# A change to a kernel

A Trainium2 kernel in Tile. Each change is traced through the code before it is run; then its result is given, and at the end why.

## The inputs

From the reference program:

~~~python
D_MODEL = 1024
BATCH = 1
SEQ = 256
DEPTH = 1
ATTN_HEADS = 6
ATTN_HEAD_DIM = 64
ATTN_WIDTH = ATTN_HEADS * ATTN_HEAD_DIM
MOBA_BLOCK = 256
MOBA_TOPK = 3
MOBA_QUERY_CHUNK = 64
SSD_HEADS = 6
SSD_HEAD_DIM = 64
SSD_WIDTH = SSD_HEADS * SSD_HEAD_DIM
SSD_GROUPS = 2
SSD_STATE = 128
SSD_CONV = 4
SSD_CHUNK = 128
XBC_WIDTH = SSD_WIDTH + 2 * SSD_GROUPS * SSD_STATE
POOL_WINDOWS = (2, 4, 8, 16)
POOL_GROUPS = len(POOL_WINDOWS)
POOL_GROUP_DIM = 64
POOL_WIDTH = POOL_GROUPS * POOL_GROUP_DIM
MIX_WIDTH = ATTN_WIDTH + SSD_WIDTH + POOL_WIDTH
IN_PROJ_WIDTH = 3 * ATTN_WIDTH + SSD_WIDTH + XBC_WIDTH + SSD_HEADS + POOL_WIDTH
FFN_HIDDEN = ((8 * D_MODEL // 3 + 255) // 256) * 256
NORM_EPS = 1e-6
NEG_INF = -1e30
CTX_LEN = 256
GRID_W = 64
N_HEADS = 8
HEAD_DIM = 64
D_ATTN = N_HEADS * 2 * HEAD_DIM
D_HYENA = D_MODEL
SHORT_CONV = 3
FILTER_EMB = 33
FILTER_ORDER = 64
DECAY_TARGET = 1e-2
FAST_DECAY_PCT = 0.3
SLOW_DECAY_PCT = 1.5
D_FF = 2816
ROPE_THETA = 10000.0
def setup_inputs(seed=0):
    out = dict(first_inputs(seed))
    for name, value in second_inputs(seed + 1).items():
        if name != "x":
            out[name + "_2"] = value
    return out
def setup_inputs(seed=0):
    import zlib
    import numpy as np
    out = dict(_drawn_inputs(seed))
    spreads = {}
    factors = {'conv_b': 3.688,
     'b_ada_2': 3.528,
     'norm_g_2': 4.758,
     'hy_conv_b_2': 8.0,
     'filt_b1_2': 6.502,
     'filt_b2_2': 5.885,
     'filt_b3_2': 4.794,
     'filt_freq_2': 8.0,
     'lambda_k1_2': 8.0,
     'subln_g_2': 8.0}
    for name, (base, spread) in spreads.items():
        noise = np.random.default_rng([zlib.crc32(name.encode()), seed]).standard_normal(out[name].shape)
        drawn = base * np.exp(spread * noise) if base else spread * noise
        out[name] = jnp.asarray(drawn.astype(out[name].dtype))
    for name, factor in factors.items():
        out[name] = (out[name] * factor).astype(out[name].dtype)
    return out
~~~

## The kernel

This version passes the check below. Parts that the changes do not touch are left out, as marked.

~~~python
import math
from contextlib import ExitStack
import numpy as np
import concourse.bass as bass
import concourse.tile as tile
import concourse.bacc as bacc
from concourse import mybir
from concourse.bass_utils import run_bass_kernel_spmd
F32 = mybir.dt.float32
F32R = mybir.dt.float32r
I32 = mybir.dt.int32
AF = mybir.ActivationFunctionType
OP = mybir.AluOpType
AX = mybir.AxisListType
T = 256
DM = 1024
HID1 = 2816
HID2 = 2816
# ... lines 19 to 25 left out
def groups_of(npairs, per):
    out = []
    i = 0
    while i < npairs:
        n = min(per, npairs - i)
        out.append((i, n))
# ... lines 32 to 40 left out
PARAMS = Cols()
for _name, _n in (("norm_ffn", 8), ("norm_g", 48), ("b_ada", 72),
# ... lines 43 to 49 left out
def rows(v):
    v = np.asarray(v).reshape(1, -1)
    return np.broadcast_to(v, (128, v.shape[1]))
def pad128(v):
    out = np.zeros((128, 1), np.float32)
    out[:v.shape[0], 0] = v
    return out
def kblocks(w):
    k, n = w.shape
    return w.reshape(k // 128, 128, n).transpose(1, 0, 2)
def chunked(w, width=CHUNK):
    k, n = w.shape
    return np.ascontiguousarray(
        w.reshape(k // 128, 128, n // width, width).transpose(2, 1, 0, 3))
def wide(w):
    k, n = w.shape
    return np.ascontiguousarray(
        w.reshape(2, k // 256, 128, n // 512, 512).transpose(3, 0, 2, 1, 4))
def down_groups(w, groups):
    return np.concatenate([wide(w[p0 * 256:(p0 + n) * 256]).reshape(-1) for p0, n in groups])
CAT_ORDER = (4, 5, 6, 7, 3, 0, 1, 2)
GRP1 = groups_of(HID1 // 256, 4)
GRP2 = groups_of(HID2 // 256, 4)
def const_tables():
# ... lines 74 to 83 left out
    for g, w in enumerate((2, 4, 8, 16)):
# ... lines 85 to 122 left out
    lo = math.log(1e-2) / 1.5
    hi = math.log(1e-2) / 0.3
    sd = np.arange(DM - 1, dtype=f32) / f32(DM - 1)
    deltas = np.concatenate([f32(lo) * (f32(1) - sd) + f32(hi) * sd, [f32(hi)]]).astype(f32)
    arg = (-tl[:, None] * np.abs(deltas)[None, :]).astype(f32)
    dec = np.exp(arg.astype(np.float64)).astype(f32)
    t["decay"] = dec[even_odd].reshape(2, 128, DM).transpose(1, 0, 2)
    return {k: np.ascontiguousarray(v.astype(np.float32)) for k, v in t.items()}
def prep(i):
    a = {}
    g = {k: np.asarray(v) for k, v in i.items()}
    a["x"] = g["x"].reshape(2, 128, DM)
    a["ctx"] = g["ctx_2"].reshape(2, 128, DM)
    a["gmix"] = np.ascontiguousarray(cols(g["norm_mix"]))
    a["gfin"] = g["norm_final"].reshape(1, DM)
    p = {
        "norm_ffn": cols(g["norm_ffn"]),
# ... lines 140 to 161 left out
    a["w_out"] = wide(g["w_out"][0].reshape(8, 128, DM)[list(CAT_ORDER)].reshape(DM, DM))
    a["w_gu"] = chunked(g["w_gate_up"][0])
    a["w_dn"] = down_groups(g["w_down"][0], GRP1)
    a["w_ada"] = np.ascontiguousarray(g["w_ada_2"][0].T.reshape(72, 128, DM))
    for s in range(2):
        a[f"w_fi{s}"] = chunked(g["w_ff_in_2"][0, s])
        a[f"w_fo{s}"] = down_groups(g["w_ff_out_2"][0, s], GRP2)
# ... lines 169 to 175 left out
    a["fw4"] = np.ascontiguousarray(np.concatenate([g["filt_w4_2"][0][:, :DM], g["filt_w4_2"][0][:, DM:]], axis=0))
    a.update(const_tables())
    return a
def body(ctx, tc, A, out, dbg=None):
    nc = tc.nc
    V, S, P, PE = nc.vector, nc.scalar, nc.gpsimd, nc.tensor
    dbg = dbg or {}
    cst = ctx.enter_context(tc.tile_pool(name="cst", bufs=1))
    wp = ctx.enter_context(tc.tile_pool(name="wp", bufs=1))
# ... lines 185 to 188 left out
    def view(t, shape):
        n = 1
        for d_ in shape[1:]:
            n *= d_
        v = t[0:shape[0], 0:n]
        if len(shape) == 3:
            v = v.rearrange("p (a b) -> p a b", a=shape[1])
        elif len(shape) == 4:
            v = v.rearrange("p (a b c) -> p a b c", a=shape[1], b=shape[2])
        elif len(shape) == 5:
            v = v.rearrange("p (a b c d) -> p a b c d", a=shape[1], b=shape[2], c=shape[3])
        return v
    def new(pool, cap, shape, dt, name, tag, bufs):
        return view(pool.tile([128, cap], dt, name=name, tag=tag, bufs=bufs), shape)
    def s8(name, shape, dt=F32):
        return new(big, 2048, shape, dt, name, "s8", NB8)
    def t2(name, shape, dt=F32):
# ... lines 206 to 213 stand in the diff
        return new(tmp, 16, shape, F32, name, "tiny", 16)
    def mm_ps(name, shape):
        return new(psp, 512, shape, F32, name, "mm", 4)
    def sm_ps(name, shape):
        return new(psp, 512, shape, F32, name, "sm", 4)
    def show(name, ap):
        if name in dbg:
            nc.sync.dma_start(dbg[name], ap)
    def f(ap):
        return ap.bitcast(F32)
    x = s8("x", [128, 2, DM])
    ident = cst.tile([128, 128], F32, name="ident")
    prm = cst.tile([128, PARAMS.n], F32, name="prm")
    gmix = cst.tile([128, 8], F32, name="gmix")
    for tb in range(2):
# ... lines 229 to 233 left out
    def pc(name, j=0, n=1):
        o, _ = PARAMS.at[name]
        return prm[:, o + j:o + j + n]
    ones = cst.tile([128, 128], F32, name="ones")
    V.memset(ones, 1.0)
    def split(src, hi, lo, eng=None):
        S.copy(hi, src)
        (eng or V).tensor_tensor(lo, src, f(hi), op=OP.subtract)
    def chunk(src, kb, w, eng=None, parts=2, apart=False):
        raw = new(wp, 2048, [128, kb, w], F32, "raw", "raw", 3)
        h0 = (kb + 1) // 2
        halves_ = ((0, h0), (h0, kb))
        if parts == 2:
            nc.sync.dma_start(raw, src)
        else:
            for a, b in halves_:
                nc.sync.dma_start(raw[:, a:b], src[:, a:b])
        his, los = [], []
        for (a, b), eng in zip(halves_, eng if isinstance(eng, tuple) else (eng, eng)):
            if not apart:
                hi = new(wp, 1024, [128, b - a, w], F32R, "whi", "whi", 4)
                lo = new(wp, 1024, [128, b - a, w], F32R, "wlo", "wlo", 4)
            elif a == 0:
                whole = [s8("wbig", [128, kb, w], F32R) for _ in range(2)]
            if apart:
                hi, lo = (t[:, a:b] for t in whole)
            n = 2 * (b - a) // parts
            for c in range(0, b - a, n):
                split(raw[:, a + c:a + c + n], hi[:, c:c + n], lo[:, c:c + n], eng)
            his.append(hi)
            los.append(lo)
        def get(k, c0, c1):
            i, kk = (0, k) if k < h0 else (1, k - h0)
            return his[i][:, kk, c0:c1], los[i][:, kk, c0:c1]
        return get
    def flat(name, off, kb, w=CHUNK):
        src = A[name]
# ... lines 271 to 274 left out
        PE.matmul(ps, wh, xh, start=first, stop=False)
        PE.matmul(ps, wh, xl, start=False, stop=False)
        return PE.matmul(ps, wl, xh, start=False, stop=last)
    def fm_block(ps, get, c0, hh, hl, ks):
        for n, k in enumerate(ks):
            mm = mm3(ps, get(k, c0, c0 + 128), (hh(k), hl(k)), n == 0, n == len(ks) - 1)
        return mm
    def fm_pair(items, hh, hl, ks):
        for n, k in enumerate(ks):
            for ps, get, c0 in items:
                mm3(ps, get(k, c0, c0 + 128), (hh(k), hl(k)), n == 0, n == len(ks) - 1)
    def tm_block(ps, get, w, hh, hl, tb, ks):
        t0 = tb * 128
        for n, k in enumerate(ks):
            wh, wl = get(k, 0, w)
            xh, xl = hh(k)[:, t0:t0 + 128], hl(k)[:, t0:t0 + 128]
            PE.matmul(ps, xh, wh, start=n == 0, stop=False)
            PE.matmul(ps, xh, wl, start=False, stop=False)
            PE.matmul(ps, xl, wh, start=False, stop=n == len(ks) - 1)
    def wide_part(ps, get, hh, hl, tb, k0, n, first, last):
        t0 = tb * 128
        for i in range(n):
            wh, wl = get(i, 0, 512)
            xh, xl = hh(k0 + i)[:, t0:t0 + 128], hl(k0 + i)[:, t0:t0 + 128]
# ... lines 299 to 301 left out
    def kb_of(t):
        return lambda k: t[:, k, :]
    def rsqrt(y, m, n):
# ... lines 305 to 308 left out
        for _ in range(3):
# ... lines 310 to 312 left out
    def sumsq(dst, src, eng=None):
        n = src.shape[-1]
        jk = new(tmp, 512, [128, n], F32, "jq", "t2", 6) if n <= 512 else wada("jq", [128, n])
        if eng is V:
# ... lines 317 to 319 left out
    def rstd(parts, scale=None):
        k = parts.shape[1]
        m = tiny("m", [128, k])
        mh = tiny("mh", [128, k])
        y = tiny("y", [128, k])
        h = tiny("h", [128, k])
        col = [slice(j, j + 1) for j in range(k)]
        if scale is None:
            for j, c in enumerate(col):
                V.tensor_scalar(m[:, c], parts[:, j, 0:1], parts[:, j, 1:2], EPS * DM, op0=OP.add, op1=OP.add)
        else:
            for j, c in enumerate(col):
                V.tensor_scalar(m[:, c], parts[:, j, 0:1], parts[:, j, 1:2], scale[:, c], op0=OP.add, op1=OP.mult)
            for j, c in enumerate(col):
                V.tensor_scalar(m[:, c], m[:, c], scale[:, c], EPS * DM, op0=OP.mult, op1=OP.add)
        V.tensor_scalar(y.bitcast(I32), m.bitcast(I32), -0.5, 1597463007.0 + 5 * 2 ** 23, op0=OP.mult, op1=OP.add)
        V.tensor_scalar(mh, m, -0.5 / DM, None, op0=OP.mult)
        for _ in range(3):
            for c in col:
                V.scalar_tensor_tensor(h[:, c], y[:, c], y[:, c], mh[:, c], op0=OP.mult, op1=OP.mult)
            for c in col:
                V.scalar_tensor_tensor(y[:, c], h[:, c], 1.5, y[:, c], op0=OP.add, op1=OP.mult)
        return y
    def by_token(src, r, share=()):
        xn = s8("xn", [128, 2, DM])
        for tb in range(2):
            for c in range(2):
                cs = slice(c * 512, c * 512 + 512)
                if tb == 1 and c in share:
                    V.tensor_scalar(xn[:, tb, cs], src[:, tb, cs], r[tb], None, op0=OP.mult)
                else:
# ... lines 351 to 358 stand in the diff
                V.tensor_scalar(xn[:, cs], src[:, cs], r, None, op0=OP.mult)
            else:
                S.activation(xn[:, cs], src[:, cs], AF.Copy, scale=r)
        return xn
    def halves(r):
        return [r[:, tb:tb + 1] for tb in range(2)]
    def turn(src, p, ps=None, tbs=(0, 1)):
        if ps is None:
            ps = sm_ps("tr", [128, 2, T])
        for i in range(2):
            b = 2 * p + i
            for tb in tbs:
                PE.transpose(ps[:, i, tb * 128:tb * 128 + 128], src[:, tb, b * 128:b * 128 + 128], ident)
        return ps
    def scaled(ps, p, gcol, shift, hi, lo):
        if shift is None:
            for i in range(2):
                S.activation(hi(2 * p + i), ps[:, i], AF.Copy, scale=gcol(2 * p + i))
                V.scalar_tensor_tensor(lo(2 * p + i), ps[:, i], gcol(2 * p + i), f(hi(2 * p + i)),
                                       op0=OP.mult, op1=OP.subtract)
            return
        t = t2("nt", [128, 2, T])
        for i in range(2):
            b = 2 * p + i
            S.activation(t[:, i], ps[:, i], AF.Identity, bias=shift(b), scale=gcol(b))
            V.tensor_copy(hi(b), t[:, i])
            V.tensor_tensor(lo(b), t[:, i], f(hi(b)), op=OP.subtract)
# ... lines 386 to 412 stand in the diff
        nc.sync.dma_start(dst, bass.AP(tensor=grows.tensor, offset=grows.offset + i * DM, ap=[[0, 128], [1, DM]]))
    def bcast_tok(r):
        ps = sm_ps("rb", [128, T])
        for j in range(2):
            b = t1("rbc", [128, 128])
            V.tensor_copy(b, r[:, j:j + 1].to_broadcast([128, 128]))
            PE.matmul(ps[:, j * 128:j * 128 + 128], b, ident, start=True, stop=True)
        return ps
    def pair_new(nm):
        return s8(nm + "h", [128, 8, T], F32R), s8(nm + "l", [128, 8, T], F32R)
    def wada(name, shape):
        return new(tmp, DM, shape, F32, name, "wada", 3)
    hh, hl = pair_new("hx")
    K8 = list(range(8))
    HH, HL = kb_of(hh), kb_of(hl)
    get0 = chunk(A["w_in"][0], 8, 256, parts=4)
# ... lines 429 to 431 left out
    for tb in range(2):
        for c in range(2):
            sumsq(sq0[:, tb, c:c + 1], x[:, tb, c * 512:c * 512 + 512], V if tb else None)
    r0 = rstd(sq0)
# ... lines 436 to 438 left out
    cc = s8("cc", [128, 2, DM])
    mod = cst.tile([128, 72], F32, name="mod")
    modc = cst.tile([128, 40], F32, name="modc")
    def ada(j0, j1):
        for c in range(j0, j1):
            w = wada("wada", [128, DM])
            nc.sync.dma_start(w, A["w_ada"][c])
            if c < 40:
                jk = wada("jk", [128, DM])
                V.scalar_tensor_tensor(jk, w, 1.0, cc[:, 1], op0=OP.mult, op1=OP.mult, accum_out=modc[:, c:c + 1])
            V.scalar_tensor_tensor(w, w, 1.0, cc[:, 0], op0=OP.mult, op1=OP.mult, accum_out=mod[:, c:c + 1])
    kscr = nc.dram_tensor("kscr", [128, 4, DM], F32, kind="Internal").ap()
    fs = cst.tile([128, 8], F32, name="fsum")
    def hyena_filter():
# ... lines 453 to 464 left out
        for l in range(3):
# ... lines 466 to 470 left out
            V.tensor_scalar(y, ps, pc(("fb1", "fb2", "fb3")[l])[0:M_], pc("ffreq")[0:M_], op0=OP.add, op1=OP.mult)
            n = t1("fn", [M_, T])
            V.tensor_scalar(n, y, 1.0 / (2 * math.pi), MAGIC, op0=OP.mult, op1=OP.add)
            V.tensor_scalar(n, n, MAGIC, None, op0=OP.subtract)
# ... lines 475 to 481 left out
        fwt = s8("fwt", [128, 2048])
        fw4 = fwt[:, 0:DM]
        tf = fwt[:, DM:DM + 512].rearrange("p (a b) -> p a b", a=4)
# ... lines 485 to 487 left out
        for hf in range(2):
            cs = slice(hf * 512, hf * 512 + 512)
            fsd = s8("fsd", [128, 2, 2, 512])
            fab = []
            for tb in range(2):
                dec = t2("dec", [128, 512])
# ... lines 494 to 498 left out
                a = t2("fa", [128, 512])
# ... lines 500 to 504 left out
                V.tensor_tensor(fsd[:, 1, tb], a, dec, op=OP.subtract)
# ... lines 506 to 508 left out
                fab.append(a)
# ... lines 510 to 518 left out
            fsds.append(fsd)
            yield
        for hf, fsd in enumerate(fsds):
            cs = slice(hf * 512, hf * 512 + 512)
            for i in range(2):
                parts = []
                for par in (i, 1 - i):
                    ps = sm_ps("ks", [128, 512])
                    PE.matmul(ps, tf[:, 2 * par + i], fsd[:, i, par], start=True, stop=True)
                    kt = t2("kt", [128, 512])
                    S.copy(kt, ps)
                    parts.append(kt)
                ks = t2("kt", [128, 512])
                P.tensor_tensor(ks, parts[0], parts[1], op=OP.add)
                P.tensor_tensor(parts[0], parts[0], parts[1], op=OP.subtract)
                for m, k_ in enumerate((ks, parts[0])):
                    nc.sync.dma_start(kscr[:, 2 * i + m, cs], k_)
                yield
    filt = hyena_filter()
    next(filt)
    xc = s8("xc", [128, 7, T])
    qk1 = s8("qk1", [128, 6, T])
    vz1 = s8("vz1", [128, 6 * T])
    v1 = vz1[:, 0:768].rearrange("p (b c) -> p b c", b=2)
    z1 = vz1[:, 768:1536].rearrange("p (b c) -> p b c", b=3)
    plm = s8("plm", [128, 3, 2, 16 + T])
# ... lines 545 to 547 left out
    def evac_win(ps, items):
        for j, (nm, i) in enumerate(items):
            src = ps[j]
            if nm == "xbc":
# ... lines 552 to 555 left out
                S.activation(t, src, AF.Identity, bias=pc("conv_b", i), scale=pc("conv_w", 3 * 7 + i))
                for k in range(3):
                    d = 3 - k
                    V.scalar_tensor_tensor(t[:, d:], src[:, :T - d], pc("conv_w", k * 7 + i), t[:, d:],
                                           op0=OP.mult, op1=OP.add)
                S.activation(xc[:, i], t, AF.Silu)
            elif nm == "q":
                V.scalar_tensor_tensor(qk1[:, i], src, 0.125, rb0, op0=OP.mult, op1=OP.mult)
            elif nm == "k":
                V.tensor_tensor(qk1[:, 3 + i], src, rb0, op=OP.mult)
            elif nm == "p":
# ... lines 567 to 571 left out
    def win_chunk(c):
        get = chunk(A["w_in"][c], 8, 256, (None, P if c in (1,2,3,4,5,6,7,8,) else None)) if c else get0
        if c == 0:
            ps = [mm_ps("win", [128, T]) for _ in range(2)]
            fm_pair([(ps[ob], get, ob * 128) for ob in range(2)], HH, HL, K8)
        else:
            ps = mm_ps("win", [128, 2, T])
            ps = [ps[:, ob] for ob in range(2)]
            for ob in range(2):
                mm = fm_block(ps[ob], get, ob * 128, HH, HL, K8)
            win_mm[c] = mm.ins
        evac_win(ps, WIN_BLOCKS[2 * c:2 * c + 2])
    def v_chunk(nm, w):
        getv = chunk(A[nm], 8, w, (None, P))
        ps = mm_ps("p" + nm, [128, 2, w])
        for tb in range(2):
            tm_block(ps[:, tb], getv, w, HH, HL, tb, K8)
# ... lines 589 to 597 left out
    next(filt)
    win_chunk(2)
    ps = v_chunk("w_v1", 134)
    nc.sync.dma_start(tri, A["tri"])
    nc.sync.dma_start(smask, A["smask"])
    for tb in range(2):
        S.activation(v1[:, tb, 256:384], ps[:, tb, 0:128], AF.Copy, scale=r0[:, tb:tb + 1])
        V.scalar_tensor_tensor(dtr[:, tb], ps[:, tb, 128:134], r0[:, tb:tb + 1], pc("dt_bias", 0, 6),
# ... lines 606 to 614 left out
    V.tensor_scalar(den, ab, 2.0, None, op0=OP.add)
    V.reciprocal(den, den)
    V.tensor_tensor(ab, ab, den, op=OP.mult)
    s2_ = tiny("s2", [128, 2, 6])
    V.tensor_tensor(s2_, ab, ab, op=OP.mult)
# ... lines 620 to 623 left out
    V.scalar_tensor_tensor(pol, pol, 2.0, ab, op0=OP.add, op1=OP.mult)
    dt = tiny("dt", [128, 2, 6])
    V.scalar_tensor_tensor(dt, dtr, 0.0, pol, op0=OP.max, op1=OP.add)
    dta = tiny("dta", [128, 2, 6])
    V.scalar_tensor_tensor(dta, dt, -1.0, bc6(al), op0=OP.mult, op1=OP.mult)
    ps = sm_ps("acu", [128, 2, 6])
# ... lines 630 to 634 left out
    ps = sm_ps("tot", [128, 6])
    PE.matmul(ps, ones, dta[:, 0], start=True, stop=True)
    dend = tiny("dend", [128, 6])
    V.tensor_tensor(dend, ps, acum[:, 0], op=OP.subtract)
    S.activation(dend, dend, AF.Exp)
    ssb = s8("ssb", [128, 2048])
# ... lines 641 to 645 left out
        ps = sm_ps("xT", [128, 6, 64])
# ... lines 647 to 650 left out
    ps = sm_ps("bT", [128, 2, 128])
# ... lines 652 to 655 left out
    ps = sm_ps("stt", [128, 6, 64])
# ... lines 657 to 660 left out
    ps = sm_ps("G", [128, 4, 128])
# ... lines 662 to 666 left out
    def ssd_decay(h):
# ... lines 668 to 673 left out
        M = t2("M", [128, 3, 128])
        S.activation(M[:, 2], psa[:, 1], AF.Exp)
        for c in range(2):
            V.scalar_tensor_tensor(M[:, c], psa[:, c], acum[:, c, h:h + 1], smask, op0=OP.subtract, op1=OP.add)
# ... lines 678 to 682 left out
    for b in range(3):
        psy = sm_ps("psy", [128, T])
        for hh_ in range(2):
# ... lines 686 to 689 left out
            M = Ms.pop(h)
# ... lines 691 to 693 left out
        V.scalar_tensor_tensor(xc[:, b], xc[:, b], pc("d_skip", b), psy, op0=OP.mult, op1=OP.add)
    next(filt)
    win_chunk(5)
    next(filt)
    csrc = A["cc"]
    nc.sync.dma_start(cc, bass.AP(tensor=csrc.tensor, offset=csrc.offset, ap=[[0, 128], [DM, 2], [1, DM]]))
# ... lines 700 to 714 left out
    ps = sm_ps("gst", [128, 2, 2])
    for tb in range(2):
# ... lines 717 to 723 left out
    for tb in range(2):
        RB = t2("RB", [128, 2, 192])
        V.tensor_copy(RB, r[:, tb, :, None].to_broadcast([128, 2, 192]))
        rbs.append(RB.rearrange("p a b -> p (a b)"))
    for b in range(3):
        ps = sm_ps("rbg", [128, T])
        for tb in range(2):
            PE.matmul(ps[:, tb * 128:tb * 128 + 128], rbs[tb][:, b * 128:b * 128 + 128], ident, start=True, stop=True)
        t = t1("nt", [128, T])
        V.scalar_tensor_tensor(t, ys[:, b], pc("ssd_norm", b), ps, op0=OP.mult, op1=OP.mult)
        split(t, ch[:, 3 + b], cl[:, 3 + b])
    pinv = t2("pinv", [128, 2, T])
# ... lines 736 to 742 left out
    P.tensor_tensor(A0[:, :, D], pl[:, :, D], pl[:, :, sh(1)], op=OP.add)
    P.tensor_tensor(A1[64:128, 0, D], A0[64:128, 0, D], A0[64:128, 0, sh(2)], op=OP.add)
    P.tensor_tensor(A1[:, 1, D], A0[:, 1, D], A0[:, 1, sh(2)], op=OP.add)
    P.tensor_copy(A1[0:64, 0, D], A0[0:64, 0, D])
    P.tensor_tensor(A0[:, 1, D], A1[:, 1, D], A1[:, 1, sh(4)], op=OP.add)
    P.tensor_tensor(A1[64:128, 1, D], A0[64:128, 1, D], A0[64:128, 1, sh(8)], op=OP.add)
    P.tensor_copy(A1[0:64, 1, D], A0[0:64, 1, D])
    P.tensor_tensor(A1[:, :, D], A1[:, :, D], pinv, op=OP.mult)
    P.tensor_tensor(A1[:, :, D], A1[:, :, D], pl[:, :, D], op=OP.subtract)
    for b in range(2):
        ps = sm_ps("pp", [128, T])
        PE.matmul(ps, pw[:, b], A1[:, b, D], start=True, stop=True)
        S.activation(ch[:, 6 + b], ps, AF.Copy, scale=pc("pool_scale", b))
        V.scalar_tensor_tensor(cl[:, 6 + b], ps, pc("pool_scale", b), f(ch[:, 6 + b]), op0=OP.mult, op1=OP.subtract)
    for c in (6, 7, 8):
        win_chunk(c)
    ps = v_chunk("w_v0", 256)
    for tb in range(2):
        S.activation(v1[:, tb, 0:256], ps[:, tb], AF.Copy, scale=r0[:, tb:tb + 1])
    def att_soft(h):
# ... lines 763 to 767 left out
        sm = t2("sm", [128, 3, 128])
        nm = tiny("nm", [128, 2])
        ssum = tiny("ssum", [128, 2])
        for i, (c0, c1) in enumerate(((1, 3), (0, 1))):
# ... lines 772 to 776 left out
        for i, (c0, c1) in enumerate(((1, 3), (0, 1))):
# ... lines 778 to 784 left out
    for b in range(3):
        po = sm_ps("po", [128, T])
        for hh_ in range(2):
# ... lines 788 to 791 left out
            next(filt, None)
            sm = Ps.pop(h)
# ... lines 794 to 796 left out
            PT = t2("PT", [128, 3, 128])
            S.copy(PT, pt)
            PE.matmul(po[o:o + 64, :], v1[:, 0, h * 64:h * 64 + 64], PT[:, 0:2].rearrange("p a c -> p (a c)"),
                      start=True, stop=False)
            PE.matmul(po[o:o + 64, 128:256], v1[:, 1, h * 64:h * 64 + 64], PT[:, 2], start=False, stop=True)
        split(po, ch[:, b], cl[:, b])
    show("cat_h", f(ch))
    show("cat_l", f(cl))
    CH, CL = (lambda i: ch[:, CAT_ORDER[i]]), (lambda i: cl[:, CAT_ORDER[i]])
    sq1 = tiny("sq1", [128, 2, 2])
    hh, hl = pair_new("hf")
    HFH, HFL = kb_of(hh), kb_of(hl)
    wps = {(c, tb): mm_ps("wo", [128, 512]) for c in range(2) for tb in range(2)}
    for c in range(2):
        get = chunk(A["w_out"][c, 0], 4, 512, P)
# ... lines 812 to 826 stand in the diff
            d = x[:, tb, c * 512:c * 512 + 512]
            V.tensor_tensor(d, d, wps[c, tb], op=OP.add)
            sumsq(sq1[:, tb, c:c + 1], d)
# ... lines 830 to 862 stand in the diff
        ga = chunk(A[wname][p], 8, 256)
        ua = chunk(A[wname][npairs + p], 8, 256)
        pg = [mm_ps("pg", [128, 512]) for _ in range(2)]
        pu = [mm_ps("pu", [128, 512]) for _ in range(2)]
        if p == 0:
            for s_ in (1, 0):
                cs = slice(s_ * T, s_ * T + T)
                SH, SL = (lambda k: jh(k)[:, cs]), (lambda k: jl(k)[:, cs])
                for ob in range(2):
                    fm_pair([(pg[ob][:, cs], ga, ob * 128), (pu[ob][:, cs], ua, ob * 128)], SH, SL, K8)
        else:
            for ps, get in ((pg, ga), (pu, ua)):
                for ob in range(2):
                    fm_block(ps[ob], get, ob * 128, jh, jl, K8)
        for ob in range(2):
            a = new(tmp, 512, [128, 512], F32, "sg", "sg", 2)
            S.activation(a, pg[ob], AF.Silu)
            ins = V.tensor_tensor(a, a, pu[ob], op=OP.mult)
            split(a, hid[q][:, 0, ob], hid[q][:, 1, ob])
        return ins
    def piece(wdn, off, n, c, half, eng=None):
        return chunk(flat(wdn, off + (2 * c + half) * n * 128 * 512, n, 512), n, 512, eng)
    def down(wdn, off, kb, streams, first, last, tail=False, eng=None, ahead={}):
        n = kb // 2
        def load(c, half, eng=None):
            return ahead.get((c, half)) or piece(wdn, off, n, c, half, eng)
        if tail:
            (h_, l_), sink = streams[0]
            ps = {(c, tb): mm_ps("pd", [128, 512]) for c in range(2) for tb in range(2)}
            for c in range(2):
                get = load(c, 0)
                for tb in range(2):
                    wide_part(ps[c, tb], get, h_, l_, tb, 0, n, True, False)
            gets = [load(c, 1) for c in range(2)]
            for tb in range(2):
                for c in range(2):
                    wide_part(ps[c, tb], gets[c], h_, l_, tb, n, n, False, True)
                    sink(ps[c, tb], c, tb, first, last)
            return
        for c in range(2):
            ps = {(i, tb): mm_ps("pd", [128, 512]) for i in range(len(streams)) for tb in range(2)}
            for half in range(2):
                get = load(c, half, eng if c == 1 else None)
                for i, ((h_, l_), sink) in enumerate(streams):
                    for tb in range(2):
# ... lines 908 to 919 stand in the diff
            acc = (lambda k: hid[k // 4][:, (k // 2) % 2, 0, k % 2], lambda k: hid[k // 4][:, (k // 2) % 2, 1, k % 2])
            last = gi == len(groups) - 1
            if last and hook:
                hook()
            down(wdn, off, 2 * n, [(acc, sink)], gi == 0, last, tail and last)
            off += 2 * n * 128 * DM
    ADA1 = (1, 1, 2, 1, 2, 1, 2, 1, 2, 1, 2)
    ADA2 = (5, 6, 6, 6, 6, 6, 6, 6, 6, 3, 0)
    acc_ = [0]
    def ada_next(n):
        j0, j1 = acc_[0], acc_[0] + n
        if n == 0:
            return
        ada(j0, j1)
        acc_[0] = j1
        V.tensor_tensor(mod[:, j0:j1], mod[:, j0:j1], pc("b_ada", j0, n), op=OP.add)
        if j0 < 40:
            j1 = min(j1, 40)
            V.tensor_tensor(modc[:, j0:j1], modc[:, j0:j1], pc("b_ada", j0, j1 - j0), op=OP.add)
    def a_col(nm, m_, sc_, g_):
        t = cst.tile([128, 8], F32, name=nm)
        V.scalar_tensor_tensor(t, m_[:, 8 * sc_:8 * sc_ + 8], 1.0, pc("norm_g", 8 * g_, 8), op0=OP.add, op1=OP.mult)
# ... lines 942 to 944 left out
    def g_col(nm, m_, k, g_, half):
        t = cst.tile([128, 8], F32, name=nm)
        V.scalar_tensor_tensor(t, m_[:, 8 * k:8 * k + 8], 0.5 if half else 1.0, pc("norm_g", 8 * g_, 8),
                               op0=OP.mult, op1=OP.mult)
        return t
    cx = s8("ctx", [128, 2, DM])
    for tb in range(2):
# ... lines 952 to 955 left out
    def ctx_norm():
        joint.extend(s8("j", [128, 4, 512], F32R) for _ in range(4))
        sq = tiny("sqc", [128, 2, 2])
        for tb in range(2):
            for c in range(2):
                sumsq(sq[:, tb, c:c + 1], cx[:, tb, c * 512:c * 512 + 512])
        to_features(by_token(cx, halves(rstd(sq))), a_col("Ac0", modc, 1, 0), sh_col(modc, 0), jpart(0, 1), jpart(1, 1))
    sq2, sq2g = tiny("sq2", [128, 2, 2]), tiny("sq2g", [128, 2, 2])
    fin = {}
    def sink1(ps, c, tb, first, last):
        cs = slice(c * 512, c * 512 + 512)
        d = x[:, tb, cs]
        V.tensor_tensor(d, d, ps, op=OP.add)
        if last:
            if not fin:
                fin["g"] = s8("gfin", [128, 2048])[:, 0:DM]
                src = A["gfin"]
                nc.sync.dma_start(fin["g"], bass.AP(tensor=src.tensor, offset=src.offset, ap=[[0, 128], [1, DM]]))
                fin["x"] = s8("xg", [128, 2, DM])
            g = fin["x"][:, tb, cs]
# ... lines 976 to 982 stand in the diff
    r1 = rstd(sq2)
    r12 = rstd(sq2g, r1)
    V.tensor_tensor(r12, r12, r1, op=OP.mult)
    to_features(by_token(xg, halves(r12), (0, 1)), a_col("Ax0", mod, 1, 0), sh_col(mod, 0), jpart(0, 0), jpart(1, 0))
    for tb in range(2):
        S.activation(x[:, tb], xg[:, tb], AF.Copy, scale=r1[:, tb:tb + 1])
    show("xs", x)
    def post_norm(acc, r, res, tb, to=None, sqn=None, eng=None):
        for c in range(2):
            cs = slice(c * 512, c * 512 + 512)
            d = res[:, tb, cs]
            V.scalar_tensor_tensor(d, acc[:, tb, cs], r, d, op0=OP.mult, op1=OP.add)
            if to is not None:
                nc.sync.dma_start(to[tb, :, cs], d)
            if sqn is not None:
# ... lines 998 to 1011 stand in the diff
        r = halves(rstd(sq))
        for tb in range(2):
            post_norm(acc, r[tb], res, tb, None, sqn)
        to_features(by_token(res, halves(rstd(sqn)), (0, 1)), acol, scol, kb_of(h_[0]), kb_of(h_[1]))
    def into_mixer(nm, acc, sq, res, m_):
        h_ = pair_new("hm" + nm)
        next_input(acc, sq, res, a_col("A2" + nm, m_, 4, 2), sh_col(m_, 3), h_)
        return h_
    def ff_stream(nm, row):
        acc = s8("fo" + nm, [128, 2, DM])
        sq = tiny("sqf", [128, 2, 2])
        def sink(ps, c, tb, first, last):
# ... lines 1024 to 1032 left out
        return acc, sq, sink
# ... lines 1034 to 1036 left out
    for gi, (p0, n) in enumerate(GRP2):
        last = gi == len(GRP2) - 1
        hid = [s8("hid", [128, 2, 2, 512], F32R) for _ in range(n)]
        for q in range(n):
            p = p0 + q
            ins = up_joint(lambda k: joint[k // 4][:, k % 4], lambda k: joint[2 + k // 4][:, k % 4],
                           "w_fi0", HID2 // 256, p, hid, q)
            with tc.issue_after(ins.ins):
                ada_next(ADA2[p])
                if p == 8:
                    grow.append(s8("grow", [128, 2, DM]))
                    row_of(grow[0][:, 0], g_col("cgx", mod, 2, 1, True), 0)
                    row_of(grow[0][:, 1], g_col("cgc", modc, 2, 1, True), 1)
        hids = [tuple((lambda k, i=i, s_=s_: hid[k // 2][:, i, k % 2, s_ * T:s_ * T + T]) for i in range(2))
                for s_ in range(2)]
        kb = 2 * n
        if not last:
            down("w_fo0", off, kb, [(hids[0], sx[2]), (hids[1], sc_[2])], gi == 0, False)
            off += kb * 128 * DM
            continue
# ... lines 1057 to 1059 left out
        down("w_fo0", off, kb, [(hids[1], sc_[2])], False, True, eng=P, ahead=ahead)
# ... lines 1061 to 1063 left out
    (hh, hl), (hch, hcl) = hx, hc
    HH, HL, CHH, CHL = kb_of(hh), kb_of(hl), kb_of(hch), kb_of(hcl)
# ... lines 1066 to 1075 left out
    V.tensor_scalar(nlam, nlam, LAM_INIT, None, op0=OP.subtract)
    sg = cst.tile([128, 128], F32, name="sg8")
    V.tensor_scalar(sg, pc("subln", 0, 128), 1.0 - LAM_INIT, None, op0=OP.mult)
    def rotate(dst, ps, scale, eng):
        w = wada("rot", [128, 2, 2, T])
        src, sw = w[:, 0], w[:, 1]
        if scale is None:
            S.copy(src, ps)
        else:
            S.mul(src, ps, scale)
        V.stream_shuffle(sw, src, [(i + 16) % 32 for i in range(32)])
        eng.tensor_tensor(sw, sw, rope[:, None, 1, :].to_broadcast([128, 2, T]), op=OP.mult)
        eng.tensor_tensor(src, src, rope[:, None, 0, :].to_broadcast([128, 2, T]), op=OP.mult)
        eng.tensor_tensor(dst, src, sw, op=OP.add)
    qf = s8("qf", [128, 8, T])
    for c in range(4):
        get = chunk(A["w_in2"][12 + c], 8, 256)
        ps = mm_ps("pq", [128, 2, T])
        for ob in range(2):
            fm_block(ps[:, ob], get, ob * 128, HH, HL, K8)
        rotate(qf[:, 2 * c:2 * c + 2], ps, 0.125, P)
    LOW, HIGH = slice(0, 64), slice(64, 128)
    def proj_kv(c):
        kk = s8("kk", [128, 2, 2, 2 * T], F32R)
        get = chunk(A["w_in2"][16 + c], 8, 256)
        def stack(src, c0):
            d0, d1 = kk[:, 0, :, c0:c0 + T], kk[:, 1, :, c0:c0 + T]
            S.copy(d0[LOW], src[LOW])
            V.tensor_tensor(d0[HIGH], src[LOW], f(d0[LOW]), op=OP.subtract)
            S.copy(d1[HIGH], src[HIGH])
            V.tensor_tensor(d1[LOW], src[HIGH], f(d1[HIGH]), op=OP.subtract)
        ps = mm_ps("pk", [128, 2, T])
        for ob in range(2):
            fm_block(ps[:, ob], get, ob * 128, HH, HL, K8)
        r_ = t2("kr", [128, 2, T])
        rotate(r_, ps, None, V)
        stack(r_, 0)
        ps = mm_ps("pkc", [128, 2, T])
        for ob in range(2):
            fm_block(ps[:, ob], get, ob * 128, CHH, CHL, K8)
        stack(ps, T)
        qq = s8("qq", [128, 2048], F32R)[:, 0:1536].rearrange("p (a b c) -> p a b c", a=3, b=2)
        src = qf[:, 2 * c:2 * c + 2]
# ... lines 1119 to 1122 left out
        V.tensor_tensor(qq[LOW, 2], src[LOW], f(qq[LOW, 0]), op=OP.subtract)
        V.tensor_tensor(qq[HIGH, 2], src[HIGH], f(qq[HIGH, 1]), op=OP.subtract)
        vv = wada("vc", [128, 2, 2, 256])
        get = chunk(A["w_in2"][20 + c], 8, 256)
        for i, (a, b) in enumerate(((HH, HL), (CHH, CHL))):
            ps = mm_ps("pv", [128, 2, 256])
            for tb in range(2):
                tm_block(ps[:, tb], get, 256, a, b, tb, K8)
# ... lines 1131 to 1133 left out
    def diff_soft(kk, qq, hh_, qb):
# ... lines 1135 to 1138 left out
        for mp in range(2):
# ... lines 1140 to 1144 left out
            e = t2("e", [128, 512])
            S.activation(e, sc, AF.Exp, bias=nm[:, mp:mp + 1], accum_out=sm2[:, mp:mp + 1])
            pts.append(e)
# ... lines 1148 to 1153 left out
    def flush(n):
        while len(waiting) > n:
            waiting.pop(0)()
    def heads(c, kk, qq, vv):
        ss = tiny("ss", [128, 4])
        o = t2("o", [128, 2, 2, 128])
        todo = [(h, qb) for h in range(2) for qb in range(2)]
        soft = {todo[0]: diff_soft(kk, qq, *todo[0])}
# ... lines 1162 to 1168 left out
        def finish():
            V.tensor_scalar(ss, ss, 1.0 / 128, EPS, op0=OP.mult, op1=OP.add)
            rr = tiny("rr", [128, 4])
            rsqrt(rr, ss, 4)
            ps = sm_ps("oT", [128, 2, T])
            for h, qb in todo:
                V.scalar_tensor_tensor(o[:, h, qb], o[:, h, qb], rr[:, 2 * h + qb:2 * h + qb + 1], sg,
                                       op0=OP.mult, op1=OP.mult)
                PE.transpose(ps[:, h, qb * 128:qb * 128 + 128], o[:, h, qb], ident)
            split(ps, oh[:, 2 * c:2 * c + 2], ol[:, 2 * c:2 * c + 2])
        for n, (h, qb) in enumerate(todo):
            if n + 1 < len(todo):
                soft[todo[n + 1]] = diff_soft(kk, qq, *todo[n + 1])
            p = soft.pop((h, qb))
# ... lines 1183 to 1188 left out
            waiting.append(lambda h=h, qb=qb, PT=PT: values(h, qb, PT))
        flush(LAG2)
        waiting.append(finish)
# ... lines 1192 to 1196 left out
    u = s8("u", [128, 8, T])
    x0 = s8("x0", [128, 8, T])
    def conv3(dst, src, blk):
        S.activation(dst, src, AF.Identity, bias=pc("hy_b", blk), scale=pc("hy_w", 24 + blk))
        V.scalar_tensor_tensor(dst[:, 1:], src[:, :T - 1], pc("hy_w", blk), dst[:, 1:], op0=OP.mult, op1=OP.add)
        V.scalar_tensor_tensor(dst[:, :T - 1], src[:, 1:], pc("hy_w", 48 + blk), dst[:, :T - 1],
                               op0=OP.mult, op1=OP.add)
    def hy_chunk(c):
        get = chunk(A["w_in2"][c], 8, 256)
        ps = mm_ps("pz", [128, 2, T])
        for ob in range(2):
            fm_block(ps[:, ob], get, ob * 128, HH, HL, K8)
        return ps
    for c in range(4):
        ps = hy_chunk(4 + c)
        for ob in range(2):
            conv3(u[:, 2 * c + ob], ps[:, ob], 8 + 2 * c + ob)
        ps = hy_chunk(8 + c)
        v_ = t2("hv", [128, 2, T])
        for ob in range(2):
            conv3(v_[:, ob], ps[:, ob], 16 + 2 * c + ob)
        V.tensor_tensor(u[:, 2 * c:2 * c + 2], u[:, 2 * c:2 * c + 2], v_, op=OP.mult)
    tb8 = wada("tb8", [128, DM])
# ... lines 1220 to 1225 left out
    def conv_time(qc):
        ps = sm_ps("uTp", [128, 2, 2, 128])
# ... lines 1228 to 1230 left out
        uTs[qc] = t2("uT", [128, 2, 256])
        S.copy(uTs[qc].rearrange("p a (b c) -> p a b c", b=2), ps)
        for blk in (2 * qc, 2 * qc + 1):
            P.tensor_scalar(u[:, blk], u[:, blk], pc("hy_bias", blk), None, op0=OP.mult)
    def conv_freq(qc):
        uT = uTs.pop(qc)
# ... lines 1237 to 1243 left out
        ta = t2("ta", [128, 2, 256])
        S.copy(ta, pa)
        wsp = s8("wsp", [128, 2, 4, 256]).rearrange("p x (a b) c -> p x a b c", a=2)
        w, sp = wsp[:, 0], wsp[:, 1]
        for m, op in enumerate((OP.add, OP.subtract)):
            V.tensor_tensor(w[:, :, m], ta, pb, op=op)
        tb_ = t2("tb", [128, 2, 256])
        tc_ = t2("tc", [128, 2, 256])
        V.tensor_tensor(ta, w[:, 0], KA, op=OP.mult)
        P.tensor_tensor(tb_, w[:, 1], KB, op=OP.mult)
        V.tensor_tensor(ta, ta, tb_, op=OP.subtract)
        P.tensor_tensor(tc_, w[:, 0], KB, op=OP.mult)
        V.tensor_tensor(tb_, w[:, 1], KA, op=OP.mult)
        V.tensor_tensor(tb_, tb_, tc_, op=OP.add)
        for i, y in enumerate((ta, tb_)):
            for m, op in ((i, OP.add), (1 - i, OP.subtract)):
                V.tensor_tensor(sp[:, m, i], y[:, 0], y[:, 1], op=op)
        sps[qc] = sp
    def conv_back(qc):
        sp = sps.pop(qc)
        for c in range(2):
# ... lines 1265 to 1274 left out
            split(t, yh[:, blk], yl[:, blk])
    STAGES = {0: ((0, 0), ), 1: ((1, 0), ), 3: ((2, 0), (0, 1), ), 4: ((1, 1), ), 6: ((2, 1), (0, 2), ), 7: ((1, 2), ), 9: ((2, 2), (0, 3), ), 10: ((1, 3), ), 12: ((2, 3), )}
    done = [0]
    def between():
        for stage, qc in STAGES.get(done[0], ()):
            (conv_time, conv_freq, conv_back)[stage](qc)
        done[0] += 1
    for c in range(4):
        ps = hy_chunk(c)
        for ob in range(2):
            conv3(x0[:, 2 * c + ob], ps[:, ob], 2 * c + ob)
# ... lines 1286 to 1290 left out
    def gate(nm, base):
        th = s8(nm, [128, 8, T])
        for c in range(4):
            get = chunk(A["w_in2"][base + c], 8, 256)
            ps = mm_ps("pgt", [128, 2, T])
            for ob in range(2):
                fm_block(ps[:, ob], get, ob * 128, HH, HL, K8)
            S.activation(th[:, 2 * c:2 * c + 2], ps, AF.Tanh, scale=0.5)
# ... lines 1299 to 1301 left out
    for c in range(4):
        get = chunk(A["w_da"][c], 8, 256)
        ps = mm_ps("pda", [128, 2, T])
        for ob in range(2):
            fm_block(ps[:, ob], get, ob * 128, kb_of(oh), kb_of(ol), K8)
        d = thd[:, 2 * c:2 * c + 2]
        V.scalar_tensor_tensor(d, d, 1.0, ps, op0=OP.add, op1=OP.mult)
# ... lines 1309 to 1313 left out
    rows_ = s8("rows", [128, 2, DM])
# ... lines 1315 to 1317 left out
    for c in range(4):
        get = chunk(A["w_hy"][c], 8, 256)
        ps = mm_ps("phy", [128, 2, T])
        for ob in range(2):
            fm_block(ps[:, ob], get, ob * 128, kb_of(yh), kb_of(yl), K8)
        d = th[1][:, 2 * c:2 * c + 2]
        V.scalar_tensor_tensor(d, d, 1.0, ps, op0=OP.add, op1=OP.mult)
        V.tensor_tensor(d, d, th[0][:, 2 * c:2 * c + 2], op=OP.add)
        S.mul(mh_[:, 2 * c:2 * c + 2], d, 0.5)
        V.scalar_tensor_tensor(ml_[:, 2 * c:2 * c + 2], d, 0.5, f(mh_[:, 2 * c:2 * c + 2]),
                               op0=OP.mult, op1=OP.subtract)
    MH, ML = kb_of(mh_), kb_of(ml_)
    yo = s8("yo", [128, 2, DM])
    sqy = tiny("sqy", [128, 2, 2])
    gets = {(c, half): chunk(A["w_o"][c, half], 4, 512, None, 2, c == 1) for c in range(2) for half in range(2)}
    hh, hl = pair_new("h1")
    prep, stage = next_block(yo, sqy, x, a_col("Ax4", mod, 7, 4), sh_col(mod, 6), (hh, hl))
    for tb in range(2):
        for c in range(2):
            cs = slice(c * 512, c * 512 + 512)
            ps = mm_ps("pwo", [128, 512])
            for half in range(2):
                wide_part(ps, gets[c, half], MH, ML, tb, 4 * half, 4, half == 0, half == 1)
            sumsq(sqy[:, tb, c:c + 1], ps)
            V.tensor_tensor(yo[:, tb, cs], ps, mrow[:, cs], op=OP.mult)
        if tb == 0:
# ... lines 1344 to 1350 stand in the diff
def kernel(**inputs):
    arrays = prep(inputs)
    nc = bacc.Bacc("TRN2", target_bir_lowering=False, num_devices=1)
    A = {}
    feed = {}
    for k, v in arrays.items():
        nm = "in_" + k + "_dram"
        A[k] = nc.dram_tensor(nm, v.shape, F32, kind="ExternalInput").ap()
        feed[nm] = v
    out = nc.dram_tensor("out_0_dram", (2, 128, DM), F32, kind="ExternalOutput").ap()
    with tile.TileContext(nc) as tc, ExitStack() as ctx:
        body(ctx, tc, A, out)
    r = run_bass_kernel_spmd(nc, [feed], core_ids=[0])
    return np.asarray(r.results[0]["out_0_dram"]).reshape(1, T, DM)
~~~

## The check

Each version is built for the chip and then run in the instruction-level simulator with its race detector on. The run must end, and the outputs must be finite and agree with the reference within bounds. A version can fail by a data race, a semaphore race, a deadlock, NaN or inf, wrong values, a read of memory that it has not written, or a refusal by the build. The simulator fills memory that was never written with NaN and refuses most reads of bytes that still belong to an earlier tile. Tile gives a tile its slot at its first write; tiles of one tag take their slots in the order in which the code first writes them, while other ready work may be reordered; a deadlock over slots is found when the kernel is built.

## Change 1, to the kernel above

~~~diff
--- before.py
+++ after.py
@@ -206,8 +206,6 @@
         return new(tmp, 512, shape, dt, name, "t2", 6)
     def t1(name, shape, dt=F32):
         return new(tmp, 256, shape, dt, name, "t1", 6)
-    def t1024(name, shape):
-        return s8(name, [128, 2048])[:, 0:DM]
     def stat_acc(name):
         return new(tmp, 256, [128, T], F32, name, "stat", 1)
     def tiny(name, shape):
@@ -351,8 +349,7 @@
                     S.activation(xn[:, tb, cs], src[:, tb, cs], AF.Copy, scale=r[tb])
         return xn
     EV = ()
-    def token_block(src, r, share):
-        xn = t1024("xn", [128, DM])
+    def token_block(xn, src, r, share):
         for c in range(2):
             cs = slice(c * 512, c * 512 + 512)
             if c in share:
@@ -386,27 +383,30 @@
     def to_features(src, gcol, shift, hi, lo):
         for p in range(4):
             scaled(turn(src, p), p, gcol, shift, hi, lo)
-    def block_features(src, tb, gcol, shift, hi, lo):
+    def block_features(src, tb, gcol, shift, hi, lo, fill=None):
         ts = slice(tb * 128, tb * 128 + 128)
+        fill = fill or (lambda i: None)
+        fill(0)
         for q in range(2):
             ps = sm_ps("tr", [128, 4, 128])
             for i in range(4):
                 b = 4 * q + i
                 PE.transpose(ps[:, i], src[:, b * 128:b * 128 + 128], ident)
-            t = None if shift is None else t2("nt", [128, 4, 128])
+            t = t2("nt", [128, 4, 128])
             for i in range(4):
                 b = 4 * q + i
-                if shift is None:
-                    S.activation(hi(b)[:, ts], ps[:, i], AF.Copy, scale=gcol(b))
-                    V.scalar_tensor_tensor(lo(b)[:, ts], ps[:, i], gcol(b), f(hi(b)[:, ts]),
-                                           op0=OP.mult, op1=OP.subtract)
-                    continue
                 if i in EV:
-                    V.tensor_scalar(t[:, i], ps[:, i], gcol(b), shift(b), op0=OP.mult, op1=OP.add)
+                    if shift is None:
+                        V.tensor_scalar(t[:, i], ps[:, i], gcol(b), None, op0=OP.mult)
+                    else:
+                        V.tensor_scalar(t[:, i], ps[:, i], gcol(b), shift(b), op0=OP.mult, op1=OP.add)
+                elif shift is None:
+                    S.activation(t[:, i], ps[:, i], AF.Copy, scale=gcol(b))
                 else:
                     S.activation(t[:, i], ps[:, i], AF.Identity, bias=shift(b), scale=gcol(b))
                 V.tensor_copy(hi(b)[:, ts], t[:, i])
                 V.tensor_tensor(lo(b)[:, ts], t[:, i], f(hi(b)[:, ts]), op=OP.subtract)
+            fill(1 + q)
     grows = nc.dram_tensor("grows", [4, DM], F32, kind="Internal").ap()
     def row_of(dst, col, i):
         nc.sync.dma_start(bass.AP(tensor=grows.tensor, offset=grows.offset + i * DM, ap=[[1, 128], [128, 8]]), col)
@@ -812,15 +812,14 @@
         for tb in range(2):
             wide_part(wps[c, tb], get, CH, CL, tb, 0, 4, True, False)
     gets = [chunk(A["w_out"][c, 1], 4, 512, P) for c in range(2)]
-    xns = {}
+    xns = s8("xn", [128, 2, DM])
     def prep(tb):
-        xns[tb] = token_block(x[:, tb], rstd(sq1[:, tb:tb + 1]), (1,))
+        token_block(xns[:, tb], x[:, tb], rstd(sq1[:, tb:tb + 1]), (1,))
     def stage_ffn(tb):
         if tb:
             prep(tb)
-        for _ in range((3,1)[tb]):
-            next(filt, None)
-        block_features(xns[tb], tb, lambda b: pc("norm_ffn", b), None, HFH, HFL)
+        block_features(xns[:, tb], tb, lambda b: pc("norm_ffn", b), None, HFH, HFL,
+                       lambda i: [next(filt, None) for _ in range(((2,0,0), (2,0,0))[tb][i])])
     for tb in range(2):
         for c in range(2):
             wide_part(wps[c, tb], gets[c], CH, CL, tb, 4, 4, False, True)
@@ -830,33 +829,41 @@
         if tb == 0:
             prep(0)
     show("x1", x)
-    def up_single(h_, wname, npairs, p, hid, q, eng, stage):
-        SH, SL = h_
-        if p == 0:
-            stage(0)
-        ga = chunk(A[wname][p], 8, 256, eng if p == 0 else None)
-        ua = chunk(A[wname][npairs + p], 8, 256, eng if p == 0 else None)
-        pg = mm_ps("pg", [128, 2, T])
-        pu = mm_ps("pu", [128, 2, T])
-        if p == 0:
-            for tb in range(2):
-                if tb:
-                    stage(1)
-                for ps, get in ((pg, ga), (pu, ua)):
-                    tm_block(ps[:, tb], get, 256, SH, SL, tb, K8)
-        else:
-            for ps, get in ((pg, ga), (pu, ua)):
-                for ob in range(2):
-                    fm_block(ps[:, ob], get, ob * 128, SH, SL, K8)
+    def gated(pg, pu):
         a = new(tmp, 512, [128, 2, T], F32, "sg", "sg", 2)
         S.activation(a, pg, AF.Silu)
-        ins = V.tensor_tensor(a, a, pu, op=OP.mult)
-        if p == 0:
+        return a, V.tensor_tensor(a, a, pu, op=OP.mult)
+    def up_first(h_, wname, npairs, hid, stage, eng, big_):
+        todo = []
+        for q, (bg, bu) in enumerate(big_):
+            if q == 0:
+                stage(0)
+            todo.append((mm_ps("pg", [128, 2, T]), chunk(A[wname][q], 8, 256, eng, 2, bg)))
+            todo.append((mm_ps("pu", [128, 2, T]), chunk(A[wname][npairs + q], 8, 256, eng, 2, bu)))
+        for tb in range(2):
+            if tb:
+                stage(1)
+            for ps, get in todo:
+                tm_block(ps[:, tb], get, 256, *h_, tb, K8)
+        def finish(q):
+            a, _ = gated(todo[2 * q][0], todo[2 * q + 1][0])
             ps = sm_ps("hT", [128, 2, T])
             for tb in range(2):
                 for ob in range(2):
                     PE.transpose(ps[:, ob, tb * 128:tb * 128 + 128], a[:, tb, ob * 128:ob * 128 + 128], ident)
-            a = ps
+            split(ps, hid[q // 2][:, q % 2, 0], hid[q // 2][:, q % 2, 1])
+        return finish
+    def up_single(h_, wname, npairs, p, hid, q, before):
+        SH, SL = h_
+        ga = chunk(A[wname][p], 8, 256)
+        ua = chunk(A[wname][npairs + p], 8, 256)
+        pg = mm_ps("pg", [128, 2, T])
+        pu = mm_ps("pu", [128, 2, T])
+        for ps, get in ((pg, ga), (pu, ua)):
+            for ob in range(2):
+                fm_block(ps[:, ob], get, ob * 128, SH, SL, K8)
+            before()
+        a, ins = gated(pg, pu)
         split(a, hid[q // 2][:, q % 2, 0], hid[q // 2][:, q % 2, 1])
         return ins
     def up_joint(jh, jl, wname, npairs, p, hid, q):
@@ -908,12 +915,21 @@
                         wide_part(ps[i, tb], get, h_, l_, tb, half * n, n, half == 0, half == 1)
                         if half:
                             sink(ps[i, tb], c, tb, first, last)
-    def ffn_single(h_, wup, wdn, npairs, groups, sink, stage, each=None, hook=None, tail=False, eng=None):
+    def ffn_single(h_, wup, wdn, npairs, groups, sink, stage, big_, each=None, hook=None, tail=False, eng=None):
         off = 0
+        left = []
+        def before():
+            if left:
+                left.pop(0)()
         for gi, (p0, n) in enumerate(groups):
             hid = [s8("hid", [128, 2, 2, 2, T], F32R) for _ in range((n + 1) // 2)]
             for q in range(n):
-                ins = up_single(h_, wup, npairs, p0 + q, hid, q, eng, stage)
+                if p0 + q == 0:
+                    finish = up_first(h_, wup, npairs, hid, stage, eng, big_)
+                    left = [lambda q=q: finish(q) for q in range(len(big_))]
+                if p0 + q < len(big_):
+                    continue
+                ins = up_single(h_, wup, npairs, p0 + q, hid, q, before)
                 if each:
                     with tc.issue_after(ins.ins):
                         each(p0 + q)
@@ -976,7 +992,7 @@
             V.tensor_tensor(g, d, fin["g"][:, cs], op=OP.mult)
             sumsq(sq2[:, tb, c:c + 1], d)
             sumsq(sq2g[:, tb, c:c + 1], g)
-    ffn_single((HFH, HFL), "w_gu", "w_dn", HID1 // 256, GRP1, sink1, stage_ffn,
+    ffn_single((HFH, HFL), "w_gu", "w_dn", HID1 // 256, GRP1, sink1, stage_ffn, ((False, False), ),
                each=lambda p: ada_next(ADA1[p]), hook=ctx_norm)
     show("x2", x)
     xg = fin["x"]
@@ -998,14 +1014,14 @@
                 sumsq(sqn[:, tb, c:c + 1], d, eng)
     def next_block(acc, sq, res, acol, scol, h_):
         sqn = tiny("sqn", [128, 2, 2])
-        xn = {}
+        xn = s8("xn", [128, 2, DM])
         def prep(tb):
             post_norm(acc, rstd(sq[:, tb:tb + 1]), res, tb, None, sqn, (V, None)[tb])
-            xn[tb] = token_block(res[:, tb], rstd(sqn[:, tb:tb + 1]), (0,))
+            token_block(xn[:, tb], res[:, tb], rstd(sqn[:, tb:tb + 1]), (0,))
         def stage(tb):
             if tb:
                 prep(tb)
-            block_features(xn[tb], tb, acol, scol, kb_of(h_[0]), kb_of(h_[1]))
+            block_features(xn[:, tb], tb, acol, scol, kb_of(h_[0]), kb_of(h_[1]))
         return prep, stage
     def next_input(acc, sq, res, acol, scol, h_):
         sqn = tiny("sqn", [128, 2, 2])
@@ -1344,7 +1360,7 @@
             prep(0)
     show("xs2", x)
     acc, sq, sink = ff_stream("x", lambda: frow)
-    ffn_single((kb_of(hh), kb_of(hl)), "w_fi1", "w_fo1", HID2 // 256, GRP2, sink, stage, tail=True, eng=P)
+    ffn_single((kb_of(hh), kb_of(hl)), "w_fi1", "w_fo1", HID2 // 256, GRP2, sink, stage, ((False, False), ), tail=True, eng=P)
     r = [rstd(sq[:, tb:tb + 1]) for tb in range(2)]
     for tb in range(2):
         post_norm(acc, r[tb], x, tb, out)
~~~

### Trace

1. Hunks in order.
- `t1024` goes. `token_block` now takes `xn` as an argument.
- `block_features` gains `fill`, called at 0, 1 and 2. With `shift is None` it now goes through a `t2` tile `nt`.
- `xns` becomes one s8 tile [128, 2, DM] instead of two. The filter steps move into `fill`.
- `up_single` is split into `gated`, `up_first` (tags mm, whi, wlo, raw, sm, sg) and a shorter `up_single` with `before`.
- `ffn_single` takes `big_`, keeps a list `left`, and skips pairs below `len(big_)`.
- Both calls pass `((False, False), )`. `next_block` uses one s8 tile.

2. `t1024` and the signature. The printed callers of `token_block` are `prep` near `xns` and `prep` in `next_block`, and both pass the new first argument. `xns[:, tb]` is [128, 1024], and `xn[:, cs]` indexes it as before. For tb 0 and 1 both 512-column halves are written before the transposes read `src[:, b * 128:b * 128 + 128]` for b = 0..7. Nothing is unwritten here. No printed use of `t1024` remains.

3. Slot pressure on s8. Formerly each call of `token_block` took an 8 KiB slot, and now both share one. The first write is in `prep(0)` and the last read in `stage(1)`. Could the longer hold block something? `hf` must be written by `stage(0)` in between, and it already had to coexist with the first `xn`. Two slots fall to one, so the need at `stage(1)` drops. The first write of `hid` moves later, into `finish(0)`, after the last read of `xns` in code order. No cycle shows.

4. The `fill` counts. Before, the calls to `next(filt, None)` were 3 and 1; now they are 2 + 2, so four in total either way. `stage(0)` calls `fill(0)` for two steps, `fill(1)` and `fill(2)` for none; `stage(1)` does the same. The filter's tail uses sm, t2 and DRAM `kscr` and allocates no s8 in the printed part. `fill(0)` runs while neither `ps` nor `t` of `block_features` is open. The filter's total is therefore preserved.

5. The new `nt` path. `S.activation(t[:, i], ps[:, i], AF.Copy, scale=gcol(b))` reads PSUM and writes fp32 in SBUF, which is legal. `t` has capacity 512 and shape 4 x 128 = 512. `hi` is then a copy and `lo` is `t - hi`, so the value is the same up to rounding. `EV` is empty, so the `tensor_scalar` arm never runs. `P` touches no PSUM here.

6. `up_first`, q = 0. `stage(0)`, then `pg`, chunk `ga`, `pu`, chunk `ua`. Each chunk takes two whi and two wlo tiles, so 4 of 4 are held until the tb = 1 matmuls. Does `stage(1)` need whi? No: it uses s8, sm, t2 and tiny. `tm_block(ps, get, 256, *h_, tb, K8)` fills `hh, hl, tb, ks` positionally, and both callers pass pairs of functions. Each tb has its own complete group (start at k = 0, stop at k = 7), and the bank's tb = 0 group is closed before the tb = 1 start. As the Trainium skill's PSUM page says, `first_mm` clears bits and not data, so the tb = 0 sums survive.

7. Deferred `finish(0)`. In the first `up_single`, p = 1, mm holds pg0, pu0, pg1: three of four. After the 8 x 3 matmuls for each ob of `pg`, `before()` pops `finish(0)`. It reads pg0 and pu0, transposes into `hT`, and splits into `hid[0][:, 0, 0]` and `hid[0][:, 0, 1]`. pu1 takes the fourth slot, so no wait runs backwards. The second `before()` finds `left` empty. `finish` and `left` are cells of `ffn_single`, and `q=q` is bound. Group 0 has n = 4, so q = 1 exists to run it before `down`.

8. What else belonged to pair 0? The old loop ran `ins = up_single(...)` for every q and then `if each: ... each(p0 + q)`. The new loop has:
`if p0 + q < len(big_): continue`
which stands before `each`. `up_first` receives no `each` either. So is `ada_next(ADA1[0])` issued anywhere?

9. Count it. `ADA1 = (1, 1, 2, 1, 2, 1, 2, 1, 2, 1, 2)` gave running totals 1, 2, 4, 5, 7, 8, 10, 11, 13, 14, 16. `ada_next` takes its start from `acc_[0]`, not from p. Without p = 0 the totals are 1, 3, 4, 6, 7, 9, 10, 12, 13, 15. After p = 10 only columns 0..14 of `mod` and `modc` are written.
`ADA2` sums to 5 + 8 x 6 + 3 + 0 = 56, and 16 + 56 = 72 was exactly the column count of `mod`. A hidden extra call would thus have run beyond `A["w_ada"]`'s 72 blocks in the passing version, so no left-out line makes up the missing column.

10. First reader. In the last group of the first FFN, `hook()` runs `ctx_norm`, which calls `a_col("Ac0", modc, 1, 0)`. That reads `m_[:, 8 * sc_:8 * sc_ + 8]`, which is `modc[:, 8:16]`. Column 15 is written by `accum_out=modc[:, c:c + 1]` only for c = 15, whose first chance is now `ada_next(5)` at p = 0 of `GRP2`, later in code. `modc` lies in the cst pool with one buffer, and no printed line sets it. The read precedes the write in program order, so Tile can only order the later write behind it. `a_col("Ax0", mod, 1, 0)` likewise reads `mod[:, 8:16]` with column 15 absent. Later, `mod` column 71 is never written at all.

11. The second FFN has no `each`, so the skip costs it nothing. `next_block`'s `xn` follows the same pattern as step 3.

12. Weighing. Slots, banks and the deferred transposes show no fault. The dropped callback is certain on every schedule: `Ac0` is computed from a column of `modc` that nothing has written. The bytes would hold the NaN fill, so NaN in the context stream would follow as a consequence. The unwritten read comes first, and that is the forecast.

Verdict before the run: it reads memory that it has not written, or goes out of bounds (chance of passing: 3 in 100).

### Result

The version read memory that it had not written, or went out of bounds.

~~~text
RuntimeError: Attempt to read data for sbuf tensor modc_176 (id: 32) accessed memory that's partially uninitialized
~~~

## Trying a fix

Steps 8 to 10 found this fault: `modc_176` (id 32) is `modc`, "partially uninitialized" because `a_col("Ac0", modc, 1, 0)` reads column 15 unwritten. The skip must still run pair 0's `each`; calling it there also restores column 15 and 71 of `mod`.

~~~diff
--- before.py
+++ after.py
@@ -929,4 +929,6 @@
                     left = [lambda q=q: finish(q) for q in range(len(big_))]
                 if p0 + q < len(big_):
+                    if each:
+                        each(p0 + q)
                     continue
                 ins = up_single(h_, wup, npairs, p0 + q, hid, q, before)
~~~

The totals return to 1, 2, 4 up to 16 before `ctx_norm`, and `ADA2` ends at 72 again. The new call has no `tc.issue_after` anchor, so its `wada` work may move earlier; its inputs are ready and its tiles follow code order, so a slot cycle is unlikely. The build already accepted the other slots. A value fault or race in the second FFN, hidden by the early stop, is the remaining risk. Chance of passing: 89 in 100.

The patched version passed the check.

The pass confirms that the unwritten read is gone and that slots and values hold with all 16 columns filled before the hook; the patched version was not run on a chip. The patch cures the fault by doing the lost work. It gives up only the anchor of pair 0's callback: `each(p0 + q)` there stands outside `tc.issue_after(ins.ins)`, unlike before the change. No other printed place needs the mend.

## Why change 1 failed

The rule that decides the case, that unwritten memory may as a rule not be read, comes from the check as described. Before the change every pair passed through `if each:`, so the columns were complete ahead of the hook. The message names no instruction, so `Ac0` as the reader is likely. By the code a chip would be harmed as well (not run): whatever lay in that column would scale one block of context features.

The trace in hindsight. The forecast was right. Step 8 decided it, by asking what else belonged to pair 0, and steps 9 and 10 carried it to the first reader; their totals hold when recounted. Step 4 leans partly on left-out filter lines. The patched version settles its count of filter steps, the slots in steps 3 and 6, and the deferred `finish(0)` in step 7 for the simulator, since it keeps all of them. The other gaps, `mod` column 15 at the read for `Ax0` in step 10 and `mod` column 71, are gone from the patched version too, because the restored call brings the totals back to 16 and 72.

To carry over. When a change peels the first trip off a loop or skips it with `continue`, list every callback after that point and sum any counter it advances, then compare the total with the columns the first reader takes.
